# Reordering the first phase of the RWKV time mix: mix order, low-rank products, PSUM plan and the ACT, DVE and PE schedules

A Trainium2 kernel in raw Bass, reviewed for correctness before it was run.

## The reference

~~~python
import jax, jax.numpy as jnp
from jax import lax
import numpy as np
D_MODEL = 1024
BATCH = 1
SEQ = 512
DEPTH = 2
DEC_BATCH = 8
DEC_SEQ = 16
PAST_LEN = 256
CHUNK = 64
N_A = DEPTH // 2
N_B = DEPTH - N_A
HEAD_A = 64
H_A = D_MODEL // HEAD_A
LORA_DECAY = 64
LORA_AAA = 64
LORA_GATE = 128
HEAD_B = 64
H_B = D_MODEL // HEAD_B
D_B = H_B * HEAD_B
D_FF = -(-8 * D_MODEL // (3 * 256)) * 256
QBLK = 128
RMS_EPS = 1e-5
GN_EPS = 64e-5
SCALE = HEAD_B ** -0.5
F32 = jnp.float32
kernel_name = 'rwkv7_fox_yoco_stream_step'
def rmsnorm(x, g):
    xf = x.astype(F32)
    y = xf * lax.rsqrt(jnp.mean(xf * xf, axis=-1, keepdims=True) + RMS_EPS)
    return (y * g.astype(F32)).astype(x.dtype)
def swiglu(x, w_gate, w_up, w_down):
    return (jax.nn.silu(x @ w_gate) * (x @ w_up)) @ w_down
def wkv7_scan(r, w, k, v, a, b, S0):
    def step(S, inp):
        r_t, w_t, k_t, v_t, a_t, b_t = inp
        sa = jnp.einsum('bhij,bhj->bhi', S, a_t)
        S = S * w_t[:, :, None, :] + sa[..., None] * b_t[:, :, None, :] + v_t[..., None] * k_t[:, :, None, :]
        y = jnp.einsum('bhij,bhj->bhi', S, r_t)
        return S, y
    xs = tuple(jnp.moveaxis(t, 1, 0) for t in (r, w, k, v, a, b))
    S, ys = lax.scan(step, S0, xs)
    return jnp.moveaxis(ys, 0, 1), S
def rwkv7_time_mix(x, shift0, S0, mu, w_r, w_k, w_v, w_o, w0, w1, w2, a0, a1, a2,
                   g1, g2, k_k, k_a, r_k, lnx_g, lnx_b):
    B, T, D = x.shape
    x_prev = jnp.concatenate([shift0[:, None, :].astype(x.dtype), x[:, :-1]], axis=1)
    xx = x_prev - x
    xr, xw, xk, xv, xa, xg = (x + xx * mu[i] for i in range(6))
    r = xr @ w_r
    k = xk @ w_k
    v = xv @ w_v
    w_log = -jax.nn.softplus(-(w0 + jnp.tanh(xw @ w1) @ w2).astype(F32)) - 0.5
    decay = jnp.exp(-jnp.exp(w_log))
    a = jax.nn.sigmoid((a0 + (xa @ a1) @ a2).astype(F32))
    g = jax.nn.sigmoid(xg @ g1) @ g2
    hs = lambda t: t.astype(F32).reshape(B, T, H_A, HEAD_A)
    r, k, v, decay, a = hs(r), hs(k), hs(v), hs(decay), hs(a)
    kk = k * k_k.astype(F32).reshape(H_A, HEAD_A)
    kk = kk / jnp.maximum(jnp.sqrt(jnp.sum(kk * kk, axis=-1, keepdims=True)), 1e-12)
    k = k * (1.0 + (a - 1.0) * k_a.astype(F32).reshape(H_A, HEAD_A))
    y, S = wkv7_scan(r, decay, k, v, -kk, kk * a, S0.astype(F32))
    mean = jnp.mean(y, axis=-1, keepdims=True)
    var = jnp.mean(jnp.square(y - mean), axis=-1, keepdims=True)
    yn = (y - mean) * lax.rsqrt(var + GN_EPS)
    yn = yn * lnx_g.astype(F32).reshape(H_A, HEAD_A) + lnx_b.astype(F32).reshape(H_A, HEAD_A)
    yn = yn + jnp.sum(r * k * r_k.astype(F32), axis=-1, keepdims=True) * v
    out = (yn.reshape(B, T, D).astype(x.dtype) * g) @ w_o
    return out, x[:, -1, :], S.astype(S0.dtype)
def shared_kv(h, kv_g, w_kvf, b_f):
    B, T, _ = h.shape
    proj = rmsnorm(h, kv_g) @ w_kvf
    k = proj[..., :D_B].reshape(B, T, H_B, HEAD_B)
    v = proj[..., D_B:2 * D_B].reshape(B, T, H_B, HEAD_B)
    logf = jax.nn.log_sigmoid((proj[..., 2 * D_B:] + b_f).astype(F32))
    return k, v, logf
def fox_attention(xn, k_all, v_all, c_all, P, w_q, w_o):
    B, T, _ = xn.shape
    q = (xn @ w_q).reshape(B, T, H_B, HEAD_B)
    outs = []
    for qs in range(0, T, QBLK):
        qe = min(qs + QBLK, T)
        n_k = P + qe
        s = jnp.einsum('bqhd,bkhd->bhqk', q[:, qs:qe], k_all[:, :n_k]).astype(F32) * SCALE
        cq = jnp.transpose(c_all[:, P + qs:P + qe], (0, 2, 1))
        ck = jnp.transpose(c_all[:, :n_k], (0, 2, 1))
        s = s + cq[..., None] - ck[:, :, None, :]
        q_pos = P + qs + jnp.arange(qe - qs)
        k_pos = jnp.arange(n_k)
        s = jnp.where(k_pos[None, :] <= q_pos[:, None], s, -jnp.inf)
        p = jax.nn.softmax(s, axis=-1)
        outs.append(jnp.einsum('bhqk,bkhd->bqhd', p.astype(v_all.dtype), v_all[:, :n_k]))
    o = jnp.concatenate(outs, axis=1).reshape(B, T, D_B)
    return o @ w_o
def trunk(x, shift0, wkv0, past_k, past_v, past_logf,
          ln1_g, ln2_g, w_gate, w_up, w_down, mu, w_r, w_k, w_v, w_o, w0, w1, w2,
          a0, a1, a2, g1, g2, k_k, k_a, r_k, lnx_g, lnx_b, kv_g, w_kvf, b_f, w_q, w_ob, final_g):
    P = past_k.shape[1]
    h = x
    new_shift = []
    new_wkv = []
    for l in range(N_A):
        out, sh, S = rwkv7_time_mix(rmsnorm(h, ln1_g[l]), shift0[l], wkv0[l], mu[l], w_r[l], w_k[l],
                                    w_v[l], w_o[l], w0[l], w1[l], w2[l], a0[l], a1[l], a2[l],
                                    g1[l], g2[l], k_k[l], k_a[l], r_k[l], lnx_g[l], lnx_b[l])
        h = h + out
        h = h + swiglu(rmsnorm(h, ln2_g[l]), w_gate[l], w_up[l], w_down[l])
        new_shift.append(sh)
        new_wkv.append(S)
    k_new, v_new, logf_new = shared_kv(h, kv_g, w_kvf, b_f)
    k_all = jnp.concatenate([past_k.astype(k_new.dtype), k_new], axis=1)
    v_all = jnp.concatenate([past_v.astype(v_new.dtype), v_new], axis=1)
    c_all = jnp.cumsum(jnp.concatenate([past_logf.astype(F32), logf_new], axis=1), axis=1)
    for j in range(N_B):
        l = N_A + j
        h = h + fox_attention(rmsnorm(h, ln1_g[l]), k_all, v_all, c_all, P, w_q[j], w_ob[j])
        h = h + swiglu(rmsnorm(h, ln2_g[l]), w_gate[l], w_up[l], w_down[l])
    y = rmsnorm(h, final_g)
    return y, jnp.stack(new_shift), jnp.stack(new_wkv), k_new, v_new, logf_new.astype(x.dtype)
def setup_inputs(seed: int = 0) -> dict:
    key = jax.random.key(seed)
    ks = iter(jax.random.split(key, 48))
    nrm = lambda shape, scale: scale * jax.random.normal(next(ks), shape, jnp.float32)
    uni = lambda shape, lo, hi: jax.random.uniform(next(ks), shape, jnp.float32, lo, hi)
    D = D_MODEL
    return {
        'x_prompt': nrm((BATCH, SEQ, D), 1.0),
        'x_sample': nrm((DEC_BATCH, DEC_SEQ, D), 1.0),
        'state_shift': nrm((N_A, DEC_BATCH, D), 1.0),
        'state_wkv': nrm((N_A, DEC_BATCH, H_A, HEAD_A, HEAD_A), 0.5),
        'cache_k': nrm((DEC_BATCH, PAST_LEN, H_B, HEAD_B), 1.0),
        'cache_v': nrm((DEC_BATCH, PAST_LEN, H_B, HEAD_B), 1.0),
        'cache_logf': jax.nn.log_sigmoid(uni((DEC_BATCH, PAST_LEN, H_B), 1.0, 4.0)),
        'ln1_g': 1.0 + nrm((DEPTH, D), 0.02),
        'ln2_g': 1.0 + nrm((DEPTH, D), 0.02),
        'w_gate': nrm((DEPTH, D, D_FF), D ** -0.5),
        'w_up': nrm((DEPTH, D, D_FF), D ** -0.5),
        'w_down': nrm((DEPTH, D_FF, D), D_FF ** -0.5),
        'mu': uni((N_A, 6, D), 0.0, 1.0),
        'w_r': nrm((N_A, D, D), D ** -0.5),
        'w_k': nrm((N_A, D, D), D ** -0.5),
        'w_v': nrm((N_A, D, D), D ** -0.5),
        'w_o': nrm((N_A, D, D), D ** -0.5),
        'w0': uni((N_A, D), -5.0, 1.0),
        'w1': nrm((N_A, D, LORA_DECAY), D ** -0.5),
        'w2': nrm((N_A, LORA_DECAY, D), 0.1 * LORA_DECAY ** -0.5),
        'a0': nrm((N_A, D), 0.5),
        'a1': nrm((N_A, D, LORA_AAA), D ** -0.5),
        'a2': nrm((N_A, LORA_AAA, D), 0.1 * LORA_AAA ** -0.5),
        'g1': nrm((N_A, D, LORA_GATE), D ** -0.5),
        'g2': nrm((N_A, LORA_GATE, D), LORA_GATE ** -0.5),
        'k_k': 0.85 + nrm((N_A, D), 0.02),
        'k_a': 1.0 + nrm((N_A, D), 0.02),
        'r_k': nrm((N_A, H_A, HEAD_A), 0.1),
        'lnx_g': 1.0 + nrm((N_A, D), 0.02),
        'lnx_b': nrm((N_A, D), 0.02),
        'kv_g': 1.0 + nrm((D,), 0.02),
        'w_kvf': nrm((D, 2 * D_B + H_B), D ** -0.5),
        'b_f': uni((H_B,), 1.0, 4.0),
        'w_q': nrm((N_B, D, D_B), D ** -0.5),
        'w_ob': nrm((N_B, D_B, D), D_B ** -0.5),
        'final_g': 1.0 + nrm((D,), 0.02),
    }
def reference(x_prompt, x_sample, state_shift, state_wkv, cache_k, cache_v, cache_logf,
              ln1_g, ln2_g, w_gate, w_up, w_down, mu, w_r, w_k, w_v, w_o, w0, w1, w2,
              a0, a1, a2, g1, g2, k_k, k_a, r_k, lnx_g, lnx_b, kv_g, w_kvf, b_f, w_q, w_ob, final_g):
    weights = (ln1_g, ln2_g, w_gate, w_up, w_down, mu, w_r, w_k, w_v, w_o, w0, w1, w2,
               a0, a1, a2, g1, g2, k_k, k_a, r_k, lnx_g, lnx_b, kv_g, w_kvf, b_f, w_q, w_ob, final_g)
    B = x_prompt.shape[0]
    dt = x_prompt.dtype
    y_p, shift_p, wkv_p, k_p, v_p, lf_p = trunk(
        x_prompt,
        jnp.zeros((N_A, B, D_MODEL), dt),
        jnp.zeros((N_A, B, H_A, HEAD_A, HEAD_A), dt),
        jnp.zeros((B, 0, H_B, HEAD_B), dt),
        jnp.zeros((B, 0, H_B, HEAD_B), dt),
        jnp.zeros((B, 0, H_B), dt),
        *weights)
    y_s, shift_s, wkv_s, k_s, v_s, lf_s = trunk(
        x_sample, state_shift, state_wkv, cache_k, cache_v, cache_logf, *weights)
    return (y_p, y_s, shift_p, wkv_p, k_p, v_p, lf_p, shift_s, wkv_s, k_s, v_s, lf_s)
_drawn_inputs = setup_inputs
def setup_inputs(seed=0):
    import zlib
    import numpy as np
    out = dict(_drawn_inputs(seed))
    spreads = {}
    factors = {'ln2_g': 2.987,
     'w1': 8.0,
     'w2': 8.0,
     'k_k': 8.794,
     'k_a': 2.703,
     'lnx_g': 4.817,
     'lnx_b': 4.442,
     'kv_g': 2.771,
     'final_g': 8.655,
     'cache_k': 3.299,
     'cache_v': 2.954,
     'cache_logf': 8.0}
    for name, (base, spread) in spreads.items():
        noise = np.random.default_rng([zlib.crc32(name.encode()), seed]).standard_normal(out[name].shape)
        drawn = base * np.exp(spread * noise) if base else spread * noise
        out[name] = __import__('jax').numpy.asarray(drawn.astype(out[name].dtype))
    for name, factor in factors.items():
        out[name] = (out[name] * factor).astype(out[name].dtype)
    return out
~~~

## The kernel before

This version passed the check below.

Parts that the change does not touch are left out, as marked.

~~~python
import numpy as np
D = 1024
P = 128
NF = D // P
TP = 512
NS = 8
TS = 16
T = TP + NS * TS
HALF = T // 2
NT = T // P
NPT = TP // P
HD = 64
NH = D // HD
PAST = 256
FFT = (12, 10)
CW = 256
NG = T // TS
LEVELS = (1, 2, 4, 8, 16, 32, 64)
SAMPLE_LEVELS = 4
TABLE = {}
_at = 0
for _name, _n in (("ident", P), ("ones", P), ("head_ones", P), ("mask_p", 3 * P), ("mask_s", 3 * P),
# ... lines 23 to 28 left out
TABLE_W = _at
MERGE_AT = TABLE["even"][0]
VECTORS = ("ln1_0", "ln1_1", "ln2_0", "ln2_1", "mu0", "mu1", "mu2", "mu3", "mu4", "mu5", "w0", "a0", "k_k", "k_a",
           "r_k", "kv_g", "final_g", "lnx_g", "lnx_b")
NV = len(VECTORS)
# ... lines 34 to 84 left out
def build(nc, src, dst):
    from concourse import bass, mybir
    F32, F32R = mybir.dt.float32, mybir.dt.float32r
    ALU, ACT, AX = mybir.AluOpType, mybir.ActivationFunctionType, mybir.AxisListType
    MUL, ADD, SUB, MAX = ALU.mult, ALU.add, ALU.subtract, ALU.max
    GAMMA = float(np.exp(-0.5))
# ... lines 91 to 115 left out
    rkv_at = fixed.at
    r_t = fixed("r_t", [NF, T])
    k_t = fixed("k_t", [NF, T])
    v_tok = fixed("v_tok", [NT, D])
# ... lines 120 to 216 left out
    s_mask = fox("s_mask", [NS, P])
    low = fox("low", [4, 2])
    row_sum = fox("row_sum", [4, 2])
    row_inv = fox("row_inv", [6, 2])
# ... lines 221 to 228 left out
    decay_prompt = nc.dram_tensor("decay_prompt", (NH, TP), F32, kind="Internal").ap()
    decay_rows = nc.dram_tensor("decay_rows", (NH * TS, P), F32, kind="Internal").ap()
    ps = nc.alloc_psum_tensor("ps", [P, 8, 512], F32)
# ... lines 232 to 245 left out
    def S(name):
        if name not in semaphores:
            semaphores[name] = nc.alloc_semaphore(name)
        return semaphores[name]
    bank_filled = [nc.alloc_semaphore(f"bank{b}_filled") for b in range(8)]
    bank_read = [nc.alloc_semaphore(f"bank{b}_read") for b in range(8)]
# ... lines 252 to 269 left out
        ins.then_inc(bank_read[place[key][0]], 1)
    def emptied(eng, key):
        bank, n, _ = place[key]
        eng.wait_ge(bank_read[bank], n + 1)
    def emptied_at(*key):
        bank, n, _ = place[key]
        return bank_read[bank], n + 1
    def filled_at(*key):
        bank, n, _ = place[key]
        return bank_filled[bank], n + 1
    stream = chunk_stream()
    first_of = {}
    for n, (w, i, _) in enumerate(stream):
        first_of.setdefault(w, n)
    C_R, C_L, C_K, C_V, C_O = (first_of[w] for w in ("w_r", "w_lora", "w_k", "w_v", "w_o"))
    C_KV, C_F, C_Q, C_OB = (first_of[w] for w in ("w_kv", "w_f", "w_q", "w_ob"))
    C_GU = [[first_of[f"w_gate{l}"], first_of[f"w_gate{l}"] + FFT[0] + 2 * D // CW] for l in (0, 1)]
    C_DN = [[first_of[f"w_down{l}{p}"] for p in (0, 1)] for l in (0, 1)]
    def lin_plan(c, n=4):
        for q in range(n):
            take(("lin", c, q), (c % 2) * 4 + q)
    MIXES = (("r", 0), ("w", 1), ("a", 4), ("g", 5), ("k", 2), ("v", 3))
    SAMPLE = NT - 1
    HALF_STATES = NS // 2 * HD
    PARTS = range(2)
    R_OF, A_OF = 0, 1
    def slot(t):
        return (t + 1) % NT
    def part_slots(part, n):
        if part:
            return 3, NT
        return (0 if n < SAMPLE_LEVELS else 1), 3
    def rms_plan(j, c):
        take(("rms", j), 2 if c % 2 else 6, 2)
    def ffn_plan(l):
        for part, tiles in enumerate(FFT):
            for n in range(tiles):
                lin_plan(C_GU[l][part] + n)
                if part == 0 and n == 0:
                    rms_plan(1 + 2 * l, C_GU[l][0])
            for mc in range(D // CW):
                for q in range(4):
                    take(("down", l, part, mc, q), (mc % 2) * 4 + q)
    take(("rms", 0), 6, 2)
    for c in range(C_R, C_L):
        if c - C_R >= 2:
            take(("low", c - C_R - 2), c % 2 * 4 + 2, 2)
        lin_plan(c)
    take(("low", 2), 2, 2)
    for c in range(C_K, C_V):
        lin_plan(c)
    for c in range(C_V, C_O):
        lin_plan(c, 3)
        if c == C_V:
            take(("zw", 0), 0, 2)
            take(("za", 0), 2, 2)
        if c == C_V + 1:
            take(("ss", 0), 6, 2)
    ROUNDS = range(NF + 2)
    PHASES = [("off", 0), ("add", 0)] + [(ph, n) for n in range(1, len(LEVELS)) for ph in ("inv", "off", "add")]
    SLOTS = len(PHASES)
    STEPS = {k: [] for k in range(SLOTS)}
    for n in range(NPT):
        for j, step in enumerate(("pre", "u", "out")):
            STEPS[3 * (n + 1) + j].append((step, n))
    for k, step, hh in ((4, "s_from", 0), (6, "s_pre", 0), (7, "s_u", 0), (9, "s_out", 0), (14, "s_state", 0)):
        STEPS[k].append((step, hh))
    def tile_of(f):
        return 0 <= f < NF
    FIRST_GRAM = SLOTS - NT
    LAST_SLOTS = 15
    OUTPUT_AT = {15: "y_t", 17: "sv_t", 18: "zg"}
    LAST_OUTPUT_AT = {1: ("zg", NF - 1), 7: ("y_t", NF - 2), 8: ("sv_t", NF - 2), 9: ("zg", NF - 2), 10: ("sv_t", NF - 1)}
# ... lines 343 to 407 left out
    UNITS = [u for g in range(NF)
             for u in (("p", g, 3), ("s", g, 0), ("p", g, 2), ("s", g, 1), ("p", g, 1), ("p", g, 0))]
    NU = len(UNITS)
    unit = {u: i for i, u in enumerate(UNITS)}
    LAST_SAMPLE = unit["s", NS - 1, 1]
# ... lines 413 to 417 left out
    def out_key(i):
        kind, a, n = UNITS[i]
        return ("out_s", a, n) if kind == "s" else ("out_p", a)
    def o_t_at(i):
        return i - 6 if 6 <= i < NU + 6 and is_sample(i - 6) else None
    def prob_banks(i):
        kind, _, n = UNITS[i]
        return (4, 2) if kind == "p" and n >= 2 else (5 if kind == "p" and n == 1 else 4, 1)
    for i in range(NU + 6):
        if i < NU:
            take(("score", i), i % 2 * 2, 1 if is_sample(i) else 2)
        if 3 <= i < NU + 3:
            take(("prob", i - 3), *prob_banks(i - 3))
        if 4 <= i < NU + 4 and out_key(i - 4) not in place:
            take(out_key(i - 4), 7 if is_sample(i - 4) else 6)
        if o_t_at(i) is not None:
            take(("o_t", o_t_at(i)), 3)
    for c in range(C_OB, C_OB + 4):
        lin_plan(c)
    ffn_plan(1)
    take(("rms", 4), 6, 2)
    USERS = ["r", "w", "a", "g", "k", "v", "o", "ffn0_raw", "ffn0", "kv_raw", "kv", "q", "ob", "ffn1_raw", "ffn1"]
    use = {n: i for i, n in enumerate(USERS)}
    def x_of(user):
        if user == "o":
            return x_hi, r_lo
        return (y_hi, y_lo) if user in ("w", "a", "g") else (x_hi, x_lo)
    class Chain:
        def __init__(self, eng, name):
            self.eng, self.sem, self.n = eng, S(name), 0
        def mark(self, ins):
            ins.then_inc(self.sem, 1)
            self.n += 1
        def wait(self):
            self.eng.wait_ge(self.sem, self.n)
        def __call__(self, ins):
            self.mark(ins)
            self.wait()
    def ring_before(c):
        return c - 4 if c - 2 == C_L else c - 2
    def made(c):
        return c + 1 if c < C_L else c
    def load_chunk(sp, c):
        w, i, n = stream[c]
# ... lines 462 to 464 left out
    def load_lora(sp):
        w, i, _ = stream[C_L]
        sp.wait_ge(S("normed"), NF)
        sp.dma_start(lora_raw[:, :, :].rearrange("p k n -> p (k n)"), src[w][i]).then_inc(S("lora_in"), 16)
    chunk_end = {C_L: filled_at("low", 2)}
    for c in list(range(C_R, C_L)) + list(range(C_K, C_V)) + list(range(C_O, C_O + 4)) + list(range(C_KV, C_KV + 4)) \
            + list(range(C_Q, C_Q + 4)) + list(range(C_OB, C_OB + 4)):
        chunk_end[c] = filled_at("lin", c, 3)
# ... lines 473 to 475 left out
    for l in (0, 1):
        for part, tiles in enumerate(FFT):
            for n in range(tiles):
                chunk_end[C_GU[l][part] + n] = filled_at("lin", C_GU[l][part] + n, 3)
            for mc in range(D // CW):
                c = C_DN[l][part] + 2 * mc
                chunk_end[c] = (S("down_first_half"), 4 * (2 * l + part) + mc + 1)
                chunk_end[c + 1] = filled_at("down", l, part, mc, 3)
    user_end = {"w": filled_at("low", 0), "a": filled_at("low", 1), "g": filled_at("low", 2),
                "r": chunk_end[C_L - 1], "k": chunk_end[C_V - 1], "v": chunk_end[C_O - 1], "o": chunk_end[C_O + 3],
                "ffn0_raw": chunk_end[C_GU[0][0] + 1], "kv_raw": chunk_end[C_KV + 1], "ffn1_raw": chunk_end[C_GU[1][0] + 1],
                "ffn0": chunk_end[C_GU[0][1] + FFT[1] - 1], "kv": chunk_end[C_F], "q": chunk_end[C_OB - 1],
                "ob": chunk_end[C_OB + 3]}
    def wait_chunk_used(eng, c):
        eng.wait_ge(*chunk_end[c])
    def make_hi(act, c):
        n = stream[c][2]
        act.wait_ge(S(f"raw{c % 2}_in"), 16 * (c // 2 + (1 if c < C_L or c % 2 != C_L % 2 else 0)))
        if c >= 2:
            wait_chunk_used(act, ring_before(c))
        act.activation(w_hi[:, c % 2, 0:n], raw[:, c % 2, 0:n], ACT.Copy).then_inc(S("w_hi_made"), 1)
    def make_lo(dve, c):
        n = stream[c][2]
        dve.wait_ge(S("w_hi_made"), made(c))
        dve.tensor_tensor(w_lo[:, c % 2, 0:n], raw[:, c % 2, 0:n], w_hi[:, c % 2, 0:n].bitcast(F32), SUB) \
           .then_inc(S("w_lo_made"), 1)
    def three(pe, out, w, wl, x, xl, start, stop):
        pe.matmul(out, w, x, start=start, stop=False)
        pe.matmul(out, w, xl, start=False, stop=False)
        return pe.matmul(out, wl, x, start=False, stop=stop)
    def chunk_views(c, tiles=NF, width=CW):
        n = tiles * width
        return (w_hi[:, c % 2, 0:n].rearrange("p (k n) -> p k n", k=tiles),
                w_lo[:, c % 2, 0:n].rearrange("p (k n) -> p k n", k=tiles))
    def make_lora_hi(act):
        act.wait_ge(S("lora_in"), 16)
        act.activation(lora_hi[:, :, :], lora_raw[:, :, :], ACT.Copy).then_inc(S("lora_hi_made"), 1)
    def make_lora_lo(dve):
        dve.wait_ge(S("lora_hi_made"), 1)
        dve.tensor_tensor(lora_lo[:, :, :], lora_raw[:, :, :], lora_hi[:, :, :].bitcast(F32), SUB).then_inc(S("lora_lo_made"), 1)
    def wait_split(pe, user, k):
        pe.wait_ge(S("x_lo_made"), 8 * use[user] + k + 1)
    RELEASED = ("w", "a", "r", "k", "o", "ffn0_raw", "kv_raw", "kv", "q", "ob", "ffn1_raw")
    LAST_CHUNKS = {"r": C_L - 1, "k": C_V - 1, "o": C_O + 3, "ffn0_raw": C_GU[0][0] + 1, "kv_raw": C_KV + 1, "q": C_OB - 1,
                   "ob": C_OB + 3, "ffn1_raw": C_GU[1][0] + 1}
    FIRST_CHUNKS = (C_R, C_K, C_V, C_O, C_GU[0][0] + 2, C_KV + 2, C_Q, C_OB, C_GU[1][0] + 2)
    def pe_features(pe, c, user):
        pe.wait_ge(S("w_lo_made"), made(c))
        if c in FIRST_CHUNKS or LAST_CHUNKS.get(user) == c:
            pe_by_tiles(pe, c, user, 0, NF)
            return
        hi, lo = chunk_views(c)
        xh, xl = x_of(user)
        for q in range(4):
            mt, t0 = q // 2, q % 2 * HALF
            bank = claim(pe, ("lin", c, q))
            for k in range(NF):
                mm = three(pe, ps[:, bank, 0:HALF], hi[:, k, mt * P:(mt + 1) * P], lo[:, k, mt * P:(mt + 1) * P],
                           xh[:, k, t0:t0 + HALF], xl[:, k, t0:t0 + HALF], k == 0, k == NF - 1)
            fill(mm, ("lin", c, q))
    def pe_by_tiles(pe, c, user, k0, k1):
        last = LAST_CHUNKS.get(user) == c
        hi, lo = chunk_views(c)
        if k0 == 0:
# ... lines 540 to 568 left out
    def pe_tokens(pe, c, user):
# ... lines 570 to 590 left out
        for q in range(3):
# ... lines 592 to 595 left out
            fill(mm, ("lin", c, q))
    def pe_pair(pe, key, c, width, user, m0=0):
        if c == C_L:
            pe.wait_ge(S("lora_lo_made"), 1)
            hi, lo = lora_hi, lora_lo
# ... lines 601 to 605 left out
        for k in range(NF):
            wait_split(pe, user, k)
            for b in range(2):
                t0 = b * HALF
                mm = three(pe, ps[:, bank + b, 0:HALF], hi[:, k, m0:m0 + P], lo[:, k, m0:m0 + P],
                           xh[:, k, t0:t0 + HALF], xl[:, k, t0:t0 + HALF], k == 0, k == NF - 1)
            if user in RELEASED and k < NF - 1:
                mm.then_inc(S("tile_released"), 1)
        fill(mm, key)
    def act_x_hi(act, user, k, source, source_made, scale=1.0):
        act.wait_ge(*source_made)
        before = [u for u in USERS[:use[user]] if x_of(u)[0] is x_of(user)[0]]
        if before and before[-1] in RELEASED and k < NF - 1:
            act.wait_ge(S("tile_released"), (NF - 1) * RELEASED.index(before[-1]) + k + 1)
        elif before:
            act.wait_ge(*user_end[before[-1]])
# ... lines 622 to 686 left out
    NORM_USERS = ["ffn0", "kv", "q", "ffn1"]
    def source_event(user, k):
        return S("x_scaled"), 8 * NORM_USERS.index(user) + k + 1
    def dve_norm_split(dve, user, gain, chunk=None):
        for k in range(NF + 1):
            if k == 4 and chunk is not None:
                make_lo(dve, chunk)
            if k < NF:
                if k >= 2:
# ... lines 696 to 700 left out
    def act_norm_split(act, user, chunk=None):
        for k in range(NF):
            if k == 4 and chunk is not None:
                make_hi(act, chunk)
            act_x_hi(act, user, k, split_f[:, k % 2, :], source_event(user, k))
    HID0 = [[0, 2 * FFT[0]], [2 * (FFT[0] + FFT[1]), 2 * (2 * FFT[0] + FFT[1])]]
# ... lines 707 to 734 left out
    def act_ffn(act, l, chain):
        for part, tiles in enumerate(FFT):
            for pair in range(tiles // 2):
                cg = C_GU[l][part] + 2 * pair
                raw = part == 0 and pair == 0
                if raw:
                    make_hi(act, cg + 1)
                    act_root(act, 1 + 2 * l, chain, rms_inv, rms_tmp)
                    act_norm_split(act, f"ffn{l}", cg + 2)
                else:
                    if part or pair > 1:
                        make_hi(act, cg + 1)
                    make_hi(act, cg + 2)
                for q in range(5):
                    n = HID0[l][part] + 4 * pair + q
                    if raw and q == 3:
                        make_hi(act, cg + 3)
                    if q < 4 and raw:
                        emptied(act, ("lin", cg, q))
# ... lines 754 to 775 left out
            for mc in range(D // CW):
                for kc in range(2):
                    c = C_DN[l][part] + 2 * mc + kc
                    if c + 1 < len(stream):
                        make_hi(act, c + 1)
    def dve_ffn(dve, l, chain):
        for part, tiles in enumerate(FFT):
            for pair in range(tiles // 2):
                cg = C_GU[l][part] + 2 * pair
                raw = part == 0 and pair == 0
                if raw:
                    make_lo(dve, cg + 1)
                    dve_rms(dve, 1 + 2 * l, chain, rms_inv, rms_tmp, squares[:, 0, :])
                    for q in range(4):
# ... lines 790 to 793 left out
                else:
                    if part or pair > 1:
                        make_lo(dve, cg + 1)
                    make_lo(dve, cg + 2)
                for q in range(5):
                    n = HID0[l][part] + 4 * pair + q
                    if raw and q == 3:
                        make_lo(dve, cg + 3)
                    if q < 4 and raw:
                        e, hid = gate_e[:, q % 2, :], gate_h[:, q % 2, :]
# ... lines 804 to 832 left out
            for mc in range(D // CW):
                for kc in range(2):
                    c = C_DN[l][part] + 2 * mc + kc
                    if c + 1 < len(stream):
                        make_lo(dve, c + 1)
                if part and mc == D // CW - 1:
                    if l == 0:
                        dve_raw(dve, "kv_raw", 2, "kv_g", 0, NF - 2)
                    else:
                        dve_square_sum(dve, 4, 0, NF - 2, squares, rms_tmp)
# ... lines 843 to 846 left out
        if l == 0:
            dve_raw(dve, "kv_raw", 2, "kv_g", NF - 2, NF)
        else:
            dve_square_sum(dve, 4, NF - 2, NF, squares, rms_tmp)
    def add_to_h(dve, key, before, m, t0):
        bank = filled(dve, key)
        if before:
            emptied(dve, before)
        read(dve.tensor_tensor(h[:, m, t0:t0 + HALF], h[:, m, t0:t0 + HALF], ps[:, bank, 0:HALF], ADD), key)
    def by_streams(ap):
        return ap.rearrange("p (g t) -> p g t", t=TS)
    def mix_at(e):
        return mix_f2[:, :] if e % 3 == 2 else mix_f[:, e % 3, :]
    def act_first(act, chain):
        act_rms(act, 0, chain, squares0, rms_inv0, rms_tmp0)
        act.wait_ge(S("shift_tab_in"), 16)
        act.activation(xn[:, :, NG - NS:, 0], shift_tab[:, :, :], ACT.Copy).then_inc(S("before_made"), 1)
        make_hi(act, 0)
        act.wait_ge(S("one_minus_mu_made"), 1)
        act_keep(act, 0)
        for k in range(NF):
            act_mix_hi(act, 0, k)
            if k == 3:
                make_hi(act, 1)
        act.activation(shift_out[:, :, :], xn[:, :, NG - NS - 1:, TS], ACT.Copy).then_inc(S("shift_out_made"), 1)
        for k in range(4):
            act_mix_hi(act, 1, k)
        make_lora_hi(act)
        act_feature_groups(act, C_R, 0, r_t)
        make_hi(act, C_R + 2)
        for k in range(4, NF):
            act_mix_hi(act, 1, k)
        act_feature_groups(act, C_R + 1, 1, r_t)
        make_hi(act, C_R + 3)
        act_low(act, 0)
        for k in range(NF):
            act_mix_hi(act, 2, k)
        act_feature_groups(act, C_R + 2, 2, r_t)
        act_low(act, 1)
        for k in range(NF):
            act_mix_hi(act, 3, k)
        for k in range(6):
            act_mix_hi(act, 4, k)
        act_feature_groups(act, C_R + 3, 3, r_t)
        make_hi(act, C_K)
        for k in range(6, NF):
            act_mix_hi(act, 4, k)
        act_low(act, 2)
        make_hi(act, C_K + 1)
        for n in range(D // CW):
            if n == D // CW - 1:
                for k in range(NF - 1):
                    act_mix_hi(act, 5, k)
            act_feature_groups(act, C_K + n, n, k_t)
            make_hi(act, C_K + n + 2)
        act_mix_hi(act, 5, NF - 1)
        for n in range(D // CW):
            act_token_groups(act, C_V + n, n)
            if C_V + n + 2 < C_O:
                make_hi(act, C_V + n + 2)
            if n == 0:
                mixes_used(act)
                act_sigmoids(act, 0)
            elif n == 1:
                act_roots(act, 0, None, chain)
            elif n == 2:
                for k in range(SLOTS):
                    act_prepare(act, 0, k, chain)
    def act_keep(act, e):
        mi, k = e // NF, e % NF
        if mi == 0:
            act.wait_ge(S("normed"), k + 1)
        if e >= 3:
            act.wait_ge(S("x_lo_made"), e - 2)
        act.activation(by_streams(mix_at(e)), xn[:, k, :, 1:], ACT.Copy, scale=one_minus_mu[:, MIXES[mi][1], k:k + 1]) \
           .then_inc(S("kept"), 1)
    def act_mix_hi(act, mi, k):
        e = NF * mi + k
        if e + 1 < NF * len(MIXES):
            act_keep(act, e + 1)
        act_x_hi(act, MIXES[mi][0], k, mix_at(e), (S("mixed"), e + 1))
    def act_low(act, m):
        key = ("low", m)
        bank = filled(act, key)
        if m == 0:
# ... lines 932 to 943 left out
    def dve_first(dve, chain):
        dve_square_sum(dve, 0, 0, NF, squares0, rms_tmp0)
        dve.wait_ge(S("vectors_in"), 16)
        mu0 = VECTORS.index("mu0")
        dve.tensor_scalar(one_minus_mu[:, :, :], vec[:, mu0:mu0 + 6, :], -1.0, 1.0, MUL, ADD).then_inc(S("one_minus_mu_made"), 1)
        dve_rms(dve, 0, chain, rms_inv0, rms_tmp0, squares0[:, 0, :])
        dve.wait_ge(S("zero_before"), 1)
        dve.wait_ge(S("before_made"), 1)
        for k in range(NF + 2):
            if k < NF:
                dve.scalar_tensor_tensor(xn[:, k, :, 1:], by_streams(h[:, k, :]), col("ln1_0", k), by_streams(rms_inv0[:, :]), MUL, MUL)
                dve.scalar_tensor_tensor(xn[:, k, 1:NG - NS, 0], h[:, k, TS - 1:TP - 1:TS], col("ln1_0", k),
                                         rms_inv0[:, TS - 1:TP - 1:TS], MUL, MUL).then_inc(S("normed"), 1)
            if 1 <= k <= NF:
                dve.wait_ge(S("normed"), k)
                dve_mix(dve, 0, k - 1)
            if k == 1:
                make_lo(dve, 0)
            if k >= 2:
                dve_x_lo(dve, "r", k - 2, mix_at(k - 2))
        make_lo(dve, 1)
        dve_mixes(dve, 1, 0, NF)
        make_lora_lo(dve)
        make_lo(dve, C_R + 2)
        dve_mixes(dve, 2, 0, NF)
        make_lo(dve, C_R + 3)
        dve_mixes(dve, 3, 0, NF)
        dve_mixes(dve, 4, 0, 6)
        make_lo(dve, C_K)
        dve_mixes(dve, 4, 6, NF)
        make_lo(dve, C_K + 1)
        emptied(dve, ("low", 2))
        chain(dve.tensor_scalar(low_g[:, :], low_g[:, :], 1.0, None, ADD))
        dve.reciprocal(low_g[:, :], low_g[:, :]).then_inc(S("low_g_made"), 1)
        dve.wait_ge(S("tables_in"), 16 * 2)
        chain(dve.tensor_scalar(neg_w0a0[:, :, :], vec[:, VECTORS.index("w0"):VECTORS.index("w0") + 2, :], -1.0, None, MUL))
        chain(dve.tensor_scalar(one_minus_ka[:, :], vec[:, VECTORS.index("k_a"), :], -1.0, 1.0, MUL, ADD))
        for hh in range(2):
            chain(dve.tensor_scalar(rk_heads[:, :, hh], vec[:, VECTORS.index("r_k"), :], tab("head")[:, hh:hh + 1], None, MUL))
        for n in range(D // CW):
            if n == D // CW - 1:
                dve_mixes(dve, 5, 0, NF - 1)
            make_lo(dve, C_K + n + 2)
        dve_mixes(dve, 5, NF - 1, NF)
        make_lo(dve, C_V + 2)
        mixes_used(dve)
        dve_keys(dve, 0)
        dve_one_plus(dve, 0, chain)
        for k in range(7):
            dve_prepare(dve, 0, k, chain)
        dve_norms(dve, 0)
        make_lo(dve, C_V + 3)
        for k in range(7, SLOTS):
            dve_prepare(dve, 0, k, chain)
    def dve_mix(dve, mi, k):
        e = NF * mi + k
        dve.wait_ge(S("kept"), e + 1)
        dve.scalar_tensor_tensor(by_streams(mix_at(e)), xn[:, k, :, 0:TS], col(f"mu{MIXES[mi][1]}", k), by_streams(mix_at(e)),
                                 MUL, ADD).then_inc(S("mixed"), 1)
    def dve_mixes(dve, mi, k0, k1):
        for k in range(k0, k1 + 1):
            if k < k1:
                dve_mix(dve, mi, k)
            if k > k0:
                dve_x_lo(dve, MIXES[mi][0], k - 1, mix_at(NF * mi + k - 1))
    def act_feature_groups(act, c, n, dst_t, scale=1.0):
        for q in range(4):
            bank = filled(act, ("lin", c, q))
            read(act.activation(dst_t[:, 2 * n + q // 2, q % 2 * HALF:(q % 2 + 1) * HALF], ps[:, bank, 0:HALF], ACT.Copy, scale=scale),
                 ("lin", c, q))
    def act_token_groups(act, c, n):
        for q in range(3):
            bank = filled(act, ("lin", c, q))
            nt = min(2, NT - 2 * q)
            read(act.activation(v_tok[:, 2 * q:2 * q + nt, n * CW:(n + 1) * CW],
                                ps[:, bank, 0:nt * CW].rearrange("p (t n) -> p t n", t=nt), ACT.Copy), ("lin", c, q))
    def pe_first(pe):
        pe.wait_ge(S("ones_in"), 16)
        pe_rms(pe, 0, rms_tmp0)
        for c in range(C_R, C_L):
            if c - C_R >= 2:
                pe_pair(pe, ("low", c - C_R - 2), C_L, CW, "wa"[c - C_R - 2], 0)
            pe_features(pe, c, "r")
        pe_pair(pe, ("low", 2), C_L, CW, "g", P)
        for c in range(C_K, C_V):
            pe_features(pe, c, "k")
        for c in range(C_V, C_O):
            pe_tokens(pe, c, "v")
            if c == C_V:
                pe.wait_ge(S("tables_in"), 16 * 2)
                pe_logits(pe, 0)
            elif c == C_V + 1:
                pe_norms(pe, 0)
    def first_half(ap, m, second=False):
        v = ap.rearrange("p (b c) -> p b c", c=2 * m) if len(ap.shape) == 2 else ap.rearrange("p u (b c) -> p u b c", c=2 * m)
        lo, hi = (m, 2 * m) if second else (0, m)
        return v[:, :, lo:hi] if len(ap.shape) == 2 else v[:, :, :, lo:hi]
    def flat_pair(bank, n=T):
        return ps[:, bank:bank + 2, :].rearrange("p b n -> p (b n)")[:, 0:n]
    def rec_free(eng):
        eng.wait_ge(*chunk_end[C_O - 1])
        for q in range(3):
            emptied(eng, ("lin", C_O - 1, q))
        eng.wait_ge(S("shift_stored"), 16)
    def mixes_used(eng):
        eng.wait_ge(S("x_lo_made"), 8 * use["v"] + NF)
    def score(f, hh, u, which):
        return gram[:, f % 2, hh, slot(u), ("ab", "br", "kr", "ka").index(which), :]
# ... lines 1052 to 1097 left out
    def pe_logits(pe, f):
        pe.wait_ge(S("low_wa2_in"), 16 * (f + 1))
        if f == 0:
            emptied(pe, ("low", 0))
            emptied(pe, ("low", 1))
            pe.wait_ge(S("low_g_made"), 1)
        for key, p0 in ((("zw", f), 0), (("za", f), 64)):
# ... lines 1105 to 1150 left out
    PACKED = range(1, len(LEVELS) - 1)
# ... lines 1152 to 1306 left out
    def act_rec(act, i, chain):
        for k in range(SLOTS):
# ... lines 1309 to 1326 left out
            if i == NF - 1 and k >= SLOTS - 5:
                act_x_hi(act, "o", k - (SLOTS - 5), r_t[:, k - (SLOTS - 5), :], emptied_at("zg", k - (SLOTS - 5)))
            if tile_of(i + 1) and k == SLOTS - 1:
                act_seeds(act, i + 1)
    def act_square(act, f):
        act.wait_ge(S("y_centred"), f + 1)
        act.activation(r_t[:, f, :], k_t[:, f, :], ACT.Square).then_inc(S("y_squared"), 1)
    def act_last_round(act, chain):
        f, done = NF - 1, NF - 2
        act_x_hi(act, "o", NF - 3, r_t[:, NF - 3, :], emptied_at("zg", NF - 3))
        filled(act, ("s_state", done, 1))
        make_hi(act, C_O)
        for k in range(1, LAST_SLOTS):
            if k == 1:
# ... lines 1341 to 1349 left out
            elif k == 11:
                act_x_hi(act, "o", done, r_t[:, done, :], emptied_at("zg", done))
        make_hi(act, C_O + 1)
        act_square(act, f)
        act_roots(act, NF, f, chain)
        act_x_hi(act, "o", f, r_t[:, f, :], (S("last_output_made"), 1))
    def act_key_tokens(act, f, k):
        for j in ((0, 1) if k == 1 else (2,)):
# ... lines 1358 to 1366 left out
    def act_scaled(act, f):
        act.wait_ge(S("var_made"), f + 1)
        bank = filled(act, ("y_t", f))
        read(act.activation(r_t[:, f, :], flat_pair(bank), ACT.Identity, scale=col("lnx_g", f), bias=col("lnx_b", f)), ("y_t", f))
    def act_sigmoids(act, f):
        if f:
# ... lines 1373 to 1454 left out
    def pool_rec(pool, i, chain):
        for k in range(SLOTS):
# ... lines 1457 to 1480 left out
            if tile_of(i) and k == 8:
                pool.wait_ge(S("k_decayed"), i + 1)
                pool.tensor_tensor(k_t[:, i, :], r_t[:, i, :], k_t[:, i, :], MUL).then_inc(S("rk_made"), 1)
    def stream_of_row():
        a = tab("stream")
# ... lines 1486 to 1492 left out
    def pool_prepare(pool, f, k, chain):
# ... lines 1494 to 1503 left out
        elif k == 13:
# ... lines 1505 to 1509 left out
            for n, at in ((NPT - 2, slice(0, TP - P)), (NPT - 1, slice(TP - P, T))):
                if f >= 2:
                    filled(pool, ("y", f - 2, n))
                pool.tensor_tensor(ra[:, f % 2, R_OF, at], r_t[:, f, at], c_mid[:, at], MUL).then_inc(S("r_made"), 1)
    def dve_rec(dve, i, chain):
        for k in range(SLOTS):
# ... lines 1516 to 1542 left out
    def dve_last_round(dve, chain):
        f, done = NF - 1, NF - 2
        def small(k):
            dve_x_lo(dve, "o", k, r_t[:, k, :])
        for k in range(LAST_SLOTS):
            if k == 0:
# ... lines 1549 to 1551 left out
            elif k == 1:
                dve_centre(dve, done, chain)
                make_lo(dve, C_O)
            elif k == 2:
                small(2)
# ... lines 1557 to 1577 left out
        dve_variance(dve, f)
        make_lo(dve, C_O + 1)
        dve_normed(dve, f)
        bank = filled(dve, ("y_t", f))
        emptied(dve, ("sv_t", f))
        read(dve.scalar_tensor_tensor(r_t[:, f, :], flat_pair(bank), col("lnx_g", f), ra[:, 0, 0, :], MUL, MUL), ("y_t", f))
        emptied(dve, ("y_t", f))
        dve.tensor_tensor(r_t[:, f, :], r_t[:, f, :], ra[:, 0, 1, :], ADD).then_inc(S("last_output_made"), 1)
        small(f)
    def dve_variance(dve, f):
        dve.wait_ge(S("y_squared"), f + 1)
        dve.tensor_reduce(stats[:, 1, :], r_t[:, f, :].rearrange("p (g i) -> p g i", i=HD), AX.X, ADD).then_inc(S("var_made"), 1)
    def dve_normed(dve, f):
        groups = k_t[:, f, :].rearrange("p (g i) -> p g i", i=HD)
# ... lines 1592 to 1744 left out
    def dve_output(dve, f, step):
        out_f = r_t[:, f, :]
        if step == 0:
            emptied(dve, ("y_t", f))
# ... lines 1749 to 1754 left out
    def pe_fox(pe):
        pe_first_raw(pe, C_KV, "kv_raw", 2)
        for c in range(C_KV + 1, C_KV + 4):
            pe_features(pe, c, "kv_raw" if c == C_KV + 1 else "kv")
        for c in range(C_KV + 4, C_KV + 8):
            pe_tokens(pe, c, "kv")
        pe_pair(pe, ("f",), C_F, P, "kv")
        for c in range(C_Q, C_Q + 4):
            pe_features(pe, c, "q")
# ... lines 1764 to 1830 left out
    def act_fox(act, chain):
        act_raw(act, "kv_raw", 2, "kv_g")
        make_hi(act, C_KV + 1)
        act_root(act, 2, chain, rms_inv, rms_tmp)
        act_norm_split(act, "kv", C_KV + 2)
        for c in range(C_KV + 2, C_KV + 4):
            make_hi(act, c + 1)
            act_feature_groups(act, c, c - C_KV, key_t)
        for c in range(C_KV + 4, C_KV + 8):
            make_hi(act, c + 1)
            act_token_groups(act, c, c - C_KV - 4)
        make_hi(act, C_Q)
        act_norm_split(act, "q")
        for c in range(C_Q, C_Q + 4):
            if c + 1 < C_OB:
                make_hi(act, c + 1)
            act_feature_groups(act, c, c - C_Q, query_t, -HD ** -0.5)
            if c == C_Q:
                act.wait_ge(S("f_abs_made"), 1)
# ... lines 1850 to 1852 left out
        for i in range(NU + 6):
# ... lines 1854 to 1863 left out
            if i < NU:
                n = unit_keys(i)
                emptied(act, ("score", i))
                for hh in range(1 if is_sample(i) else 2):
                    ins = act.activation(probs[i % 4][:, hh, 0:n], probs[i % 4][:, hh, 0:n], ACT.Exp, scale=-1.0,
                                         bias=low[:, i % 4, hh:hh + 1], accum_out=row_sum[:, i % 4, hh:hh + 1])
                ins.then_inc(S("exp_made"), 1)
            if i == 14:
                make_hi(act, C_OB)
            j = i - 4
            if 0 <= j < NU:
# ... lines 1875 to 1894 left out
        for f in range(NF):
            emptied(act, ("o_t", LAST_SAMPLE))
            act_x_hi(act, "ob", f, query_t[:, f, :], emptied_at("out_p", f))
    def dve_fox(dve, chain):
        def scaled_keys(c):
            for q in range(4):
                bank = filled(dve, ("lin", c, q))
                t0 = q % 2 * HALF
                read(dve.tensor_tensor(key_t[:, 2 * (c - C_KV) + q // 2, t0:t0 + HALF], ps[:, bank, 0:HALF], rms_inv[:, t0:t0 + HALF], MUL),
                     ("lin", c, q))
        make_lo(dve, C_KV + 1)
        dve_rms(dve, 2, chain, rms_inv, rms_tmp, squares[:, 0, :])
        scaled_keys(C_KV)
        dve_norm_split(dve, "kv", "kv_g", C_KV + 2)
        scaled_keys(C_KV + 1)
        for c in range(C_KV + 2, C_KV + 8):
            make_lo(dve, c + 1)
        make_lo(dve, C_Q)
        bank = filled(dve, ("f",))
        read(dve.tensor_scalar(halves(logf[:, :]), pair_of(bank, 2 * NH), b_f[0:2 * NH, :], None, ADD), ("f",))
        dve_norm_split(dve, "q", "ln1_1")
        make_lo(dve, C_Q + 1)
        dve.wait_ge(S("x_scaled"), 8 * NORM_USERS.index("q") + NF)
        emptied(dve, ("f",))
# ... lines 1919 to 1938 left out
        for c in range(C_Q + 2, C_OB):
            make_lo(dve, c)
        def scan_past(s, half):
            dve.wait_ge(S(f"past_log{s % 2}_in"), 16 * (s // 2 + 1))
            dve.tensor_tensor_scan(past_decay[:, half, 1:PAST], tab("ones")[:, 0:1].broadcast_to([P, PAST - 1]),
                                   past_log[:, s % 2, half, 0:PAST - 1], 0.0, MUL, SUB).then_inc(S("past_scanned"), 1)
        for i in range(NU + 1):
            if i < NU:
# ... lines 1947 to 1954 left out
                for hh in range(1 if kind == "s" else 2):
                    decay = past_decay[:, n, :] if kind == "s" else key_decay[:, a % 2, hh, 0:keys]
                    ins = dve.tensor_tensor_reduce(probs[i % 4][:, hh, 0:keys], ps[:, bank + hh, 0:keys], decay, 1.0, 3e38, ADD, ALU.min,
                                                   accum_out=low[:, i % 4, hh:hh + 1])
                read(ins, key)
            j = i - 1
# ... lines 1961 to 2016 left out
    with block:
        @block.sync
        def _(sp):
# ... lines 2020 to 2113 left out
            load_key_decay(0)
            sp.wait_ge(S("tile_released"), (NF - 1) * RELEASED.index("q") + 4)
            load_past(0)
            load_key_decay(1)
# ... lines 2118 to 2249 left out
OUTPUTS = {"y": (P, NF, T), "shift": (P, NF, NS + 1), "state_p": (NF, P, HD), "state_s": (NF, P, NS, HD),
# ... lines 2251 to 2266 left out
def kernel(**inputs):
# ... lines 2268 to 2273 left out
    for name, a in packed.items():
        arrays[f"in_{name}"] = a
        src[name] = nc.dram_tensor(f"in_{name}", a.shape, mybir.dt.from_np(a.dtype), kind="ExternalInput").ap()
    for name, shape in OUTPUTS.items():
        dst[name] = nc.dram_tensor(f"out_{name}", shape, mybir.dt.float32, kind="ExternalOutput").ap()
# ... lines 2279 to 2282 left out
~~~

## The change

The change makes the key mix before the gate mix, so that PE can start on the `w_k` chunks while the gate's input is still being split. The three low-rank products move to later points: `low 0` before the last `w_r` chunk, `low 1` after it, and `low 2` after the first `w_k` chunk. The bank plan, `USERS`, `RELEASED`, and the interleaving of evacuations and weight splits on ACT and DVE follow the new order, so that PE waits less.

~~~diff
--- before.py
+++ after.py
@@ -287,9 +287,9 @@
     C_DN = [[first_of[f"w_down{l}{p}"] for p in (0, 1)] for l in (0, 1)]
     def lin_plan(c, n=4):
         for q in range(n):
             take(("lin", c, q), (c % 2) * 4 + q)
-    MIXES = (("r", 0), ("w", 1), ("a", 4), ("g", 5), ("k", 2), ("v", 3))
+    MIXES = (("r", 0), ("w", 1), ("a", 4), ("k", 2), ("g", 5), ("v", 3))
     SAMPLE = NT - 1
     HALF_STATES = NS // 2 * HD
     PARTS = range(2)
     R_OF, A_OF = 0, 1
@@ -311,14 +311,16 @@
                 for q in range(4):
                     take(("down", l, part, mc, q), (mc % 2) * 4 + q)
     take(("rms", 0), 6, 2)
     for c in range(C_R, C_L):
-        if c - C_R >= 2:
-            take(("low", c - C_R - 2), c % 2 * 4 + 2, 2)
+        if c == C_L - 1:
+            take(("low", 0), 6, 2)
         lin_plan(c)
-    take(("low", 2), 2, 2)
+    take(("low", 1), 2, 2)
     for c in range(C_K, C_V):
         lin_plan(c)
+        if c == C_K:
+            take(("low", 2), 2, 2)
     for c in range(C_V, C_O):
         lin_plan(c, 3)
         if c == C_V:
             take(("zw", 0), 0, 2)
@@ -435,9 +437,9 @@
     for c in range(C_OB, C_OB + 4):
         lin_plan(c)
     ffn_plan(1)
     take(("rms", 4), 6, 2)
-    USERS = ["r", "w", "a", "g", "k", "v", "o", "ffn0_raw", "ffn0", "kv_raw", "kv", "q", "ob", "ffn1_raw", "ffn1"]
+    USERS = ["r", "w", "a", "k", "g", "v", "o", "ffn0_raw", "ffn0", "kv_raw", "kv", "q", "ob", "ffn1_raw", "ffn1"]
     use = {n: i for i, n in enumerate(USERS)}
     def x_of(user):
         if user == "o":
             return x_hi, r_lo
@@ -514,9 +516,9 @@
         dve.wait_ge(S("lora_hi_made"), 1)
         dve.tensor_tensor(lora_lo[:, :, :], lora_raw[:, :, :], lora_hi[:, :, :].bitcast(F32), SUB).then_inc(S("lora_lo_made"), 1)
     def wait_split(pe, user, k):
         pe.wait_ge(S("x_lo_made"), 8 * use[user] + k + 1)
-    RELEASED = ("w", "a", "r", "k", "o", "ffn0_raw", "kv_raw", "kv", "q", "ob", "ffn1_raw")
+    RELEASED = ("w", "r", "a", "k", "o", "ffn0_raw", "kv_raw", "kv", "q", "ob", "ffn1_raw")
     LAST_CHUNKS = {"r": C_L - 1, "k": C_V - 1, "o": C_O + 3, "ffn0_raw": C_GU[0][0] + 1, "kv_raw": C_KV + 1, "q": C_OB - 1,
                    "ob": C_OB + 3, "ffn1_raw": C_GU[1][0] + 1}
     FIRST_CHUNKS = (C_R, C_K, C_V, C_O, C_GU[0][0] + 2, C_KV + 2, C_Q, C_OB, C_GU[1][0] + 2)
     def pe_features(pe, c, user):
@@ -868,38 +870,41 @@
             act_mix_hi(act, 0, k)
             if k == 3:
                 make_hi(act, 1)
         act.activation(shift_out[:, :, :], xn[:, :, NG - NS - 1:, TS], ACT.Copy).then_inc(S("shift_out_made"), 1)
-        for k in range(4):
+        for k in range(NF):
             act_mix_hi(act, 1, k)
-        make_lora_hi(act)
-        act_feature_groups(act, C_R, 0, r_t)
-        make_hi(act, C_R + 2)
-        for k in range(4, NF):
-            act_mix_hi(act, 1, k)
+            if k == 1:
+                act_feature_groups(act, C_R, 0, r_t)
+                make_hi(act, C_R + 2)
+            elif k == 4:
+                make_lora_hi(act)
         act_feature_groups(act, C_R + 1, 1, r_t)
         make_hi(act, C_R + 3)
-        act_low(act, 0)
         for k in range(NF):
             act_mix_hi(act, 2, k)
-        act_feature_groups(act, C_R + 2, 2, r_t)
-        act_low(act, 1)
+            if k == 2:
+                act_feature_groups(act, C_R + 2, 2, r_t)
+            elif k == 5:
+                act_low(act, 0)
         for k in range(NF):
             act_mix_hi(act, 3, k)
-        for k in range(6):
+            if k == 5:
+                make_hi(act, C_K)
+                act_feature_groups(act, C_R + 3, 3, r_t)
+        make_hi(act, C_K + 1)
+        for k in range(NF):
             act_mix_hi(act, 4, k)
-        act_feature_groups(act, C_R + 3, 3, r_t)
-        make_hi(act, C_K)
-        for k in range(6, NF):
-            act_mix_hi(act, 4, k)
-        act_low(act, 2)
-        make_hi(act, C_K + 1)
+            if k == 2:
+                act_low(act, 1)
         for n in range(D // CW):
             if n == D // CW - 1:
                 for k in range(NF - 1):
                     act_mix_hi(act, 5, k)
             act_feature_groups(act, C_K + n, n, k_t)
             make_hi(act, C_K + n + 2)
+            if n == 0:
+                act_low(act, 2)
         act_mix_hi(act, 5, NF - 1)
         for n in range(D // CW):
             act_token_groups(act, C_V + n, n)
             if C_V + n + 2 < C_O:
@@ -961,18 +966,20 @@
                 make_lo(dve, 0)
             if k >= 2:
                 dve_x_lo(dve, "r", k - 2, mix_at(k - 2))
         make_lo(dve, 1)
-        dve_mixes(dve, 1, 0, NF)
+        dve_mixes(dve, 1, 0, 4)
+        make_lo(dve, C_R + 2)
+        dve_mixes(dve, 1, 4, NF)
         make_lora_lo(dve)
-        make_lo(dve, C_R + 2)
+        make_lo(dve, C_R + 3)
         dve_mixes(dve, 2, 0, NF)
-        make_lo(dve, C_R + 3)
-        dve_mixes(dve, 3, 0, NF)
-        dve_mixes(dve, 4, 0, 6)
+        dve_mixes(dve, 3, 0, 7)
         make_lo(dve, C_K)
-        dve_mixes(dve, 4, 6, NF)
+        dve_mixes(dve, 3, 7, NF)
+        dve_mixes(dve, 4, 0, 4)
         make_lo(dve, C_K + 1)
+        dve_mixes(dve, 4, 4, NF)
         emptied(dve, ("low", 2))
         chain(dve.tensor_scalar(low_g[:, :], low_g[:, :], 1.0, None, ADD))
         dve.reciprocal(low_g[:, :], low_g[:, :]).then_inc(S("low_g_made"), 1)
         dve.wait_ge(S("tables_in"), 16 * 2)
@@ -1020,14 +1027,16 @@
     def pe_first(pe):
         pe.wait_ge(S("ones_in"), 16)
         pe_rms(pe, 0, rms_tmp0)
         for c in range(C_R, C_L):
-            if c - C_R >= 2:
-                pe_pair(pe, ("low", c - C_R - 2), C_L, CW, "wa"[c - C_R - 2], 0)
+            if c == C_L - 1:
+                pe_pair(pe, ("low", 0), C_L, CW, "w", 0)
             pe_features(pe, c, "r")
-        pe_pair(pe, ("low", 2), C_L, CW, "g", P)
+        pe_pair(pe, ("low", 1), C_L, CW, "a", 0)
         for c in range(C_K, C_V):
             pe_features(pe, c, "k")
+            if c == C_K:
+                pe_pair(pe, ("low", 2), C_L, CW, "g", P)
         for c in range(C_V, C_O):
             pe_tokens(pe, c, "v")
             if c == C_V:
                 pe.wait_ge(S("tables_in"), 16 * 2)
~~~

## The check

The check is the build for the chip, then a run in the instruction-level simulator with its race detector on. The run must end, and the outputs must be finite and agree with the reference within bounds. The ways it can end:

A. it passes
B. a data race: two accesses to the same memory (SBUF, PSUM or DRAM) that nothing orders, a PSUM bank conflict among them
C. a semaphore race: a wait that different increments can meet, or an increment or clear that is not ordered with a wait and can change what the wait sees
D. deadlock or hang: instructions wait on each other for ever, whether the build finds the cycle, the simulator stops, or the run times out
E. NaN or inf turns up in an output or on the way
F. wrong values: finite, but they differ from the reference by more than the check allows
G. a read of memory that was never written or still holds another tile's data, or an access out of bounds
H. the build refuses the kernel: no space, an operand or instruction that the hardware rules do not allow, or a check of the builder such as low-precision accumulation
I. the chip stops the program with an error

## The review, before the run

Chunk numbers used here: `w_r` is 0–3, lora is 4, `w_k` is 5–8, `w_v` is 9–12.

**Release counts.** PE now increments `tile_released` in the order w (`low 0`), r (chunk 3), a (`low 1`), k (chunk 8), seven each. This matches `RELEASED = ("w", "r", "a", "k", ...)`. The split for a waits for 1–7, k for 8–14, g for 15–21 and v for 22–28. Tile 7 uses `user_end`. g is still not in the list and PE does not increment for it. Safe.

**Split counts.** `MIXES` and `USERS` agree (k is 3, g is 4). The mu indices travel with the names, and ACT and DVE both walk `mi` in order. Safe.

**PSUM.**
- Banks 6 and 7 hold rms, lin 1, `low 0`, lin 3, lin 5.
- Banks 2 and 3 hold lin 0, lin 2, `low 1`, `low 2`, lin 6.
- PE fills in that order. ACT empties lin 1 before `low 0`, `low 0` before lin 3, and `low 1` before `low 2`.
- While `low 2` fills banks 2 and 3, ACT reads banks 4–7, so no bank is shared.

**Deadlock, traced with numbers.**
- `make_hi` and `make_lo` both run 0, 1, 2, 3, 5, 6, 7.
- ACT's split of a needs `low 0`. That needs lin 1 read, `lora_lo_made` and x_lo 15, and all three come earlier.
- Chunk 3 needs `low 0` emptied, which is `act_low(act, 0)` after a's tile 5. That point does not need chunk 3.
- k's split needs r released. DVE reaches `make_lo(C_K)` after x_lo 30, and ACT has done `make_hi(act, C_K)` before x_hi 30.
- g's tile 4 needs DVE past `make_lo(C_K + 1)`, whose hi part ACT made before g began.
- `low 2` needs chunk 5, x_lo 39 and `low 1` emptied, all available.
- DVE's `emptied(dve, ("low", 2))` comes after ACT's `make_hi` of chunk 7, whose raw load should need only `make_lo` of chunk 5.
- The visible code has no cycle. The SP order is hidden: a wait for `low 2` before the load of chunk 6 would now hang.

**SBUF lifetimes: the place of least trust.** Before the change, PE finished `low 2` before chunk 5. Any ACT write of `k_t`, which waits for `filled(act, ("lin", c, q))`, therefore came after the last read of `y_hi`, `y_lo`, `lora_hi` and `lora_lo`. Now `pe_features(pe, c, "k")` for chunk 5 precedes `pe_pair(pe, ("low", 2), C_L, CW, "g", P)`. ACT runs `act_feature_groups(act, C_K + n, n, k_t)` with n = 0 before `act_low(act, 2)`. `k_t[:, 0:2, :]` is thus written while PE reads y and lora for g, and nothing orders the two.

This is harmless only if those 5 KiB of `k_t` share no bytes with those operands. The allocations are not shown, so sizes must decide. Per partition:
- h, x_hi, x_lo, y_hi, y_lo, r_t, k_t and v_tok are 20 KiB each, 160 in all.
- raw, w_hi and w_lo add 48.
- xn adds 21.25, lora hi and lo add 16, and the mix ring adds 7.5.
- Tables and low outputs add roughly 11.

That is about 264 KiB. The Trainium skill (SBUF — State Buffer) gives 224 KiB active and about 208 usable, so 40 to 56 KiB must overlap.

x, xn, r_t and the weight ring are live throughout. In the old order the natural overlays are y and lora on k_t and v_tok, because both were dead before C_K was evacuated. v_tok is still safe, since its first write follows `low 2` on PE. The first two tiles of k_t are not safe. The diff adds neither a wait on `filled_at("low", 2)` before the first k_t write nor an allocation change. An escape exists if that corner of k_t overlays only dead scratch such as lora_raw or squares0.

The earlier r_t evacuation is fine: lin 0 is filled only after every xn and x_lo of r. lin 2's evacuation follows a's tile 0, hence `lora_lo_made`.

**Numerics.** Arithmetic is unchanged.

Chances: A 35, B 50, C 2, D 7, E 1, F 3, G 1, H 1, I 0.

Forecast: B

## The result

The version failed with a data race.

~~~text
RaceCondition: Single-core race (core 0)
WRITE(k_t_61) without proper synchronization with prior op READ(y_hi_85) which is PE instruction #581, but this WRITE is only synchronized with PE instructions through #569.
Prior Instruction I-4765 :  PE Matmult out=[dt.float32@ps_set+1024:[[4096, 128], [1, 320]]] in=[dt.float32r@y_hi_85_set:[[5120, 128], [1, 320]], dt.float32r@lora_lo_83_set+128:[[2048, 128], [1, 128]]] start_tensor_calc=False stop_tensor_calc=False tile_size=(128, 128) tile_position=(0, 0) 
Current Instruction I-1248 : ACT Activation wait:S[bank4_filled]>=3 out=[dt.float32@k_t_61_set:[[5120, 128], [1, 320]]] in=[dt.float32@ps_set+2048:[[4096, 128], [1, 320]], 0, 1, 0] func=ActivationFunctionType.Copy  update:S[bank4_read]++1
~~~

## The repair

A later version passed the same check. Against the failing version:

~~~diff
--- before.py
+++ after.py
@@ -894,22 +894,25 @@
         make_hi(act, C_K + 1)
         for k in range(NF):
             act_mix_hi(act, 4, k)
             if k == 2:
                 act_low(act, 1)
         for n in range(D // CW):
             if n == D // CW - 1:
                 for k in range(NF - 1):
                     act_mix_hi(act, 5, k)
+            if n == 0:
+                make_hi(act, C_K + 2)
+                act_low(act, 2)
+                act_feature_groups(act, C_K, 0, k_t)
+                continue
             act_feature_groups(act, C_K + n, n, k_t)
             make_hi(act, C_K + n + 2)
-            if n == 0:
-                act_low(act, 2)
         act_mix_hi(act, 5, NF - 1)
         for n in range(D // CW):
             act_token_groups(act, C_V + n, n)
             if C_V + n + 2 < C_O:
                 make_hi(act, C_V + n + 2)
             if n == 0:
                 mixes_used(act)
                 act_sigmoids(act, 0)
             elif n == 1:
~~~

## Why

The fault is a lost order between two uses of the same SBUF bytes. `k_t` and `y_hi` are separate tensors in the code. The tool reports a write to `k_t` against a read of `y_hi`, so their allocations share bytes. Both reported ranges start at the base of their tensor and are 320 fp32 columns wide, so the bases lie close together. The exact addresses are not shown.

Before the change, two things kept the uses apart:
- On PE, `pe_pair(pe, ("low", 2), C_L, CW, "g", P)` stood before the loop `for c in range(C_K, C_V)`. A full bank of chunk `C_K` therefore implied that the last read of y and lora was over.
- On ACT, `act_low(act, 2)` stood before the loop that evacuates into `k_t`, and its `bank = filled(act, key)` waits for the end of that product.

The change removed both. On PE, `pe_features(pe, c, "k")` for `C_K` now comes first and `low 2` follows under `if c == C_K:`. On ACT, `act_feature_groups(act, C_K + n, n, k_t)` with n = 0 now comes before `act_low(act, 2)`.

The message fits this pair.
- **The write.** The ACT instruction reads PSUM at element 2048, which is bank 4, after `S[bank4_filled]>=3`. In the plan, bank 4 is q = 0 of the odd chunks, so the third fill belongs to chunk 5, which is `C_K`. The output is `k_t[:, 0, 0:320]`, the first evacuation.
- **The read.** The PE matmul writes element 1024, which is bank 2, and reads `lora_lo` at +128. That is `low 2` with `m0=P`, k = 0, b = 0, and the third product of `three`, `pe.matmul(out, wl, x, ...)`.
- **The gap.** Nine matmuls for q = 1 to 3 of the last feature tile and then three of `low 2` lead from #569 to #581. This holds if the counter counts matmuls and q runs in order inside that tile. The fill of bank 4 covers #569 and nothing later, so no wait orders #581 before the write.

The repair adds a branch for n = 0 that runs `act_low(act, 2)` and then `act_feature_groups(act, C_K, 0, k_t)`. `act_low` waits for the bank that the last matmul of `low 2` fills. That matmul follows every read of `y_hi`, `y_lo`, `lora_hi` and `lora_lo` for g. ACT takes its stream in order, so all its later `k_t` writes follow too. This cures the fault: the order is real, and PE keeps its new sequence.

`continue` and the removal of the old `if n == 0: act_low(act, 2)` only keep the work from being done twice. Moving `make_hi(act, C_K + 2)` ahead has nothing to do with the race. It waits for q = 3 of chunk `C_K`, which PE fills before `low 2`, so the split of chunk `C_K + 2` need not wait for `low 2`. That the wait alone would pass with `make_hi` left after the evacuation is not run.

The new wait closes no cycle. `low 2` uses banks 2 and 3, which need `low 1` emptied, and `act_low(act, 1)` comes earlier on ACT. It does not need banks 4 to 7 of chunk `C_K` emptied. The passing run agrees.

The evidence does not settle whether the failing version would have given wrong numbers. The run names one pair, and conflicts of later `k_t` writes with `y_lo` or the lora operands are not shown.

## On a chip

It could do harm: ACT could overwrite y bytes that PE has yet to read, and the gate's low-rank product would then silently come out wrong. The Trainium skill (Trainium Architecture — The Big Picture) says that engines run in parallel, ordered only by semaphores, and that unsynchronised access to one memory is a real hazard. Whether it would strike depends on timing that no run shows: #581 comes soon after #569, the last instruction that ACT's wait covers, so for this pair PE may finish first. The run names no later pair.

## The review in hindsight

The review was right and named the pair that the tool reported: the `k_t` evacuation of chunk 5 against PE's reads of y for g. The deciding step was to ask what had ordered that write before the change, and to see that `pe_features(pe, c, "k")` now precedes `pe_pair(pe, ("low", 2), C_L, CW, "g", P)`. The sum of about 264 KiB against 224 then made an overlay necessary, and lifetimes pointed to y on `k_t`. It also named the missing wait, on `filled_at("low", 2)` before the first `k_t` write, which the repair supplies through `act_low`.

One small omission is real. It described the old protection only as PE's order, although `act_low(act, 2)` also stood before the evacuation loop on ACT. Seeing that would have pointed to moving that call back in ACT's own stream, as the repair does; that this move alone is enough was not run.

## What to carry to other kernels

When a schedule change moves the last reader of a buffer past a later product, list every write that relied on that product's completion as proof that the buffer was dead. A semaphore for a filled bank covers the producer's work up to that fill, not what the producer issues next. Add up the SBUF bytes per partition: if the tensors exceed the capacity, some share memory, and a write to one name can race with a read of another. Where the overwriting engine already waits for the last reader, as ACT does here in `act_low`, a cheap repair to try is to put that wait ahead of its first overwriting instruction; then check that the wait closes no cycle and that writes to those bytes from other engines or DMAs are ordered too.
